# A change to a kernel

A Trainium2 kernel in raw Bass. Each change is traced through the code before it is run; then its result is given, and at the end why.

## The inputs

From the reference program:

~~~python
D_MODEL = 1024
BATCH = 1
SEQ = 1024
DEPTH = 1
DEC_BATCH = 8
DEC_SEQ = 4
PAST_LEN = 4096
PAGE_SIZE = 128
EPS = 1e-6
N_MEM = 256
SSD_HEADS = 8
SSD_HEAD_DIM = 64
SSD_WIDTH = SSD_HEADS * SSD_HEAD_DIM
SSD_GROUPS = 2
SSD_STATE = 128
SSD_CONV = 4
SSD_CHUNK = 128
SSD_CONV_DIM = SSD_WIDTH + 2 * SSD_GROUPS * SSD_STATE
ATT_HEADS = 8
ATT_KV_HEADS = 2
ATT_GROUP = ATT_HEADS // ATT_KV_HEADS
ATT_HEAD_DIM = 64
ATT_WIDTH = ATT_HEADS * ATT_HEAD_DIM
ATT_KV_WIDTH = ATT_KV_HEADS * ATT_HEAD_DIM
WINDOW = 128
ATT_SCALE = ATT_HEAD_DIM ** -0.5
MIX_WIDTH = SSD_WIDTH + ATT_WIDTH
X_HEADS = 4
X_HEAD_DIM = D_MODEL // X_HEADS
X_SCALE = X_HEAD_DIM ** -0.5
D_FF = -(-8 * D_MODEL // (3 * 256)) * 256
IN_SPLITS = (SSD_WIDTH, SSD_CONV_DIM, SSD_HEADS, ATT_WIDTH, ATT_KV_WIDTH, ATT_KV_WIDTH)
IN_DIM = sum(IN_SPLITS)
SPLIT_AT = tuple(int(s) for s in np.cumsum(IN_SPLITS)[:-1])
kernel_name = 'hymba_ssd_swa_sink_memxattn_step'
~~~

The reference program's inputs, by name, type and shape:

~~~text
x_prompt: float32 [1, 1024, 1024]
x_sample: float32 [8, 4, 1024]
state_ssm: float32 [1, 8, 8, 64, 128]
state_conv: float32 [1, 8, 3, 1024]
cache_win_k: float32 [1, 8, 128, 2, 64]
cache_win_v: float32 [1, 8, 128, 2, 64]
cache_mem_k: float32 [1, 8, 256, 4, 256]
cache_mem_v: float32 [1, 8, 256, 4, 256]
mem_prompt: float32 [1, 256, 1024]
g_mix_pre: float32 [1, 1024]
w_in: float32 [1, 1024, 2312]
conv_w: float32 [1, 4, 1024]
conv_b: float32 [1, 1024]
dt_bias: float32 [1, 8]
a_log: float32 [1, 8]
d_skip: float32 [1, 8]
g_ssd_norm: float32 [1, 512]
sinks: float32 [1, 8]
w_out: float32 [1, 1024, 1024]
g_mix_post: float32 [1, 1024]
g_x_pre: float32 [1, 1024]
w_xq: float32 [1, 1024, 1024]
g_mem: float32 [1, 1024]
w_xk: float32 [1, 1024, 1024]
w_xv: float32 [1, 1024, 1024]
w_xo: float32 [1, 1024, 1024]
g_x_post: float32 [1, 1024]
g_ffn_pre: float32 [1, 1024]
w_gate: float32 [1, 1024, 2816]
w_up: float32 [1, 1024, 2816]
w_down: float32 [1, 2816, 1024]
g_ffn_post: float32 [1, 1024]
~~~

## The kernel

This version passes the check below. Parts that the changes do not touch are left out, as marked.

~~~python
from contextlib import ExitStack
import concourse.bass as bass
from concourse import mybir
F32 = mybir.dt.float32
F32R = mybir.dt.float32r
ALU = mybir.AluOpType
ACT = mybir.ActivationFunctionType
ds = bass.ds
P = 128
D = 1024
KT = D // P
SEQ = 1024
# ... lines 13 to 25 left out
EPS = 1e-6
# ... lines 27 to 38 left out
def group_rows(t):
    return NS if t == NCH else P
# ... lines 41 to 155 left out
        at = window(c, 3, halves(3), ())
        for k in range(KT):
            do["memory"](MEM0 + 8 * (c - 6) + k, place(at, k))
def build_mixers(nc, spent, io, mixT, residual, ident, h_hi, h_lo, panels):
    ctx = ExitStack()
    with ctx:
        def sb(name, shape, dt=F32):
            return ctx.enter_context(nc.sbuf_tensor(name, shape, dt))
# ... lines 164 to 199 left out
        mhalf = sb("c_mhalf", [P, 9])
# ... lines 201 to 243 left out
        bank = [ctx.enter_context(nc.psum_tensor(f"bank{n}", [P, 512], F32)) for n in range(8)]
# ... lines 245 to 254 left out
        S = {n: sem(n) for n in names}
# ... lines 256 to 360 left out
        def _(pool):
# ... lines 362 to 430 left out
            def usq(c):
                pool.wait_ge(S["usq_done"], ready(2 * c + 1))
                pool.tensor_tensor(rsu[:], ssu[:], eps[:, 0:2], ALU.add).then_inc(S["um_done"], 1)
                pool.wait_ge(S["um_done"], ready(c))
                pool.tensor_tensor(rsu[:], rsu[:], mhalf[:, 0:2], ALU.pow).then_inc(S["ur_done"], 1)
# ... lines 436 to 449 left out
        def _(act):
# ... lines 451 to 486 left out
            def cv0(c, j0):
                g, i = place(c)
                acc = conv_place(where_of(c))[0]
                for j in range(j0, j0 + 4):
# ... lines 491 to 493 left out
                    act.activation(acc[:, j, :], proj[:, g % 2, j, P * i:P * i + P], ACT.Identity,
                                   bias=convb[:, j:j + 1], scale=convw[:, 0, j:j + 1]).then_inc(S["conv0_done"], 1)
# ... lines 496 to 499 left out
            def gates(c):
                g, i = place(c)
                act.wait_ge(S["zs_done"], ready(c - 1))
                act.activation(tz[:], proj[:, g % 2, T_Z:T_Z + 4, 3 + P * i:3 + P * i + P], ACT.Tanh, scale=0.5).then_inc(S["tanhz_done"], 1)
            def kq(c):
# ... lines 505 to 507 left out
                act.activation(qs[:], proj[:, g % 2, T_Q:T_Q + 4, cols], ACT.Copy, scale=0.125).then_inc(S["qs_done"], 1)
# ... lines 509 to 534 left out
            def usq(c):
                act.wait_ge(S["u_done"], ready(c))
                for q in range(2):
                    act.activation(un[:, 256 * q:256 * q + 256], yt[:, 256 * q:256 * q + 256], ACT.Square,
                                   scale=1.0 / 16, accum_out=ssu[:, q:q + 1]).then_inc(S["usq_done"], 1)
# ... lines 540 to 580 left out
            def start():
# ... lines 582 to 591 left out
                act.activation(convw[:].rearrange("p t k -> p (t k)"), bank[7][:, 0:32], ACT.Copy, scale=0.5).then_inc(S["cols_done"], 1)
                act.activation(convb[:], bank[7][:, 32:40], ACT.Copy, scale=0.5).then_inc(S["cols_done"], 1)
                act.activation(gssd[:], bank[7][:, 40:44], ACT.Copy).then_inc(S["cols_done"], 1)
                act.activation(dna[:, 0:8], nega[:], ACT.Exp).then_inc(S["cols_done"], 1)
                act.activation(dna[:, 8:16], nsink[:], ACT.Copy, scale=-1.0).then_inc(S["cols_done"], 1)
                act.wait_ge(S["cols_done"], ready(4))
                act.activation(nega[:], dna[:, 0:8], ACT.Copy, scale=-1.0).then_inc(S["cols_done"], 1)
# ... lines 599 to 606 left out
        def _(dve):
# ... lines 608 to 629 left out
            def dt_part(d, step):
# ... lines 631 to 635 left out
                if step == 0:
                    dve.wait_ge(S["dtT_done"], ready(2 * d + 1))
                    dve.wait_ge(S["adt_done"], ready(d - 1))
                    dve.tensor_tensor(v3(dx), v3(bank[4][:, 384:408]), bc(dtb[0:rows, :].rearrange("p (o n) -> p o n", o=1), [rows, chunks, 8]),
                                      ALU.add).then_inc(S["dt_steps"], 1)
                    dve.wait_ge(S["dt_steps"], ready(6 * d))
                    dve.scalar_tensor_tensor(v(dna), v(dx), -1.0, v(dx), ALU.mult, ALU.min).then_inc(S["dt_steps"], 1)
                elif step == 1:
                    dve.wait_ge(S["dt_exp"], ready(2 * d))
                    dve.tensor_scalar(v(du), v(de), 1.0, None, ALU.add).then_inc(S["dt_steps"], 1)
                    dve.wait_ge(S["dt_steps"], ready(6 * d + 2))
                    dve.tensor_scalar(v(dv), v(du), -1.0, 1e-30, ALU.add, ALU.max).then_inc(S["dt_steps"], 1)
# ... lines 648 to 651 left out
                else:
# ... lines 653 to 657 left out
                    dve.tensor_tensor(v(dl), v(dl), v(dv), ALU.add).then_inc(S["dt_steps2"], 1)
# ... lines 659 to 667 left out
            def tap(c, t):
# ... lines 669 to 676 left out
                dve.tensor_tensor(acc, acc, tc_, ALU.add).then_inc(S["conv_done"], 1)
# ... lines 678 to 686 left out
            def xc_(c):
# ... lines 688 to 690 left out
                dve.scalar_tensor_tensor(xc[:], tc_, 1.0, acc, ALU.add, ALU.mult).then_inc(S["xc_done"], 1)
# ... lines 692 to 714 left out
            def sc_(c, r):
# ... lines 716 to 719 left out
                for h in range(4):
                    q = 4 * r + h
                    dve.tensor_tensor_reduce(sc[:, h, :], bank[5 + h % 2][:, 256 * (h // 2):256 * (h // 2) + 256], mask[:],
                                             1.0, -3.0e38, ALU.add, ALU.max, mx[:, q:q + 1]).then_inc(S["msk_done"], 1)
# ... lines 724 to 739 left out
            def yd_(c):
# ... lines 741 to 743 left out
                dve.tensor_tensor(yt[:], bank[7][:], yd[:], ALU.add).then_inc(S["t_ydiag"], 1)
            def yo(c):
# ... lines 746 to 752 left out
                dve.tensor_tensor(yt[:], yt[:], un[:], ALU.add).then_inc(S["t_y"], 1)
# ... lines 754 to 756 left out
            def cs(c):
                dve.wait_ge(S["chst_done"], ready(c))
                dve.wait_ge(S["sdec_done"], ready(c))
                dve.tensor_tensor(st[:], bank[2][:], st[:], ALU.add).then_inc(S["state_done"], 1)
# ... lines 761 to 980 left out
def mix_samples(nc, spent, io, mixT, ident, B):
    R = NS
    proj, bank, w = B["proj"], B["bank"], B
# ... lines 984 to 1028 left out
    S, raw_full = w["S"], w["raw_full"]
# ... lines 1030 to 1050 left out
    at = {e: {n: k + 1 for k, n in enumerate(names)} for e, names in order.items()}
# ... lines 1052 to 1056 left out
    def after(e, name):
        return sems[e], at[e][name]
# ... lines 1059 to 1062 left out
    ctm_done, btm_done, stT_pe, stT_done, yoff_done, ch_done, sdec_done, snew_done = (
        sem(n) for n in "s_ctm s_btm s_stTpe s_stT s_yoff s_ch s_sdec s_snew".split())
# ... lines 1065 to 1109 left out
    def _(pool):
# ... lines 1111 to 1150 left out
        pool.tensor_tensor(rsu, ssu, w["eps"][0:R, 0:2], ALU.add).then_inc(*step("pool", "um"))
        pool.wait_ge(*after("pool", "um"))
        pool.tensor_tensor(rsu, rsu, w["mhalf"][0:R, 0:2], ALU.pow).then_inc(*step("pool", "ur"))
    @block.scalar
    def _(act):
# ... lines 1156 to 1188 left out
        act.activation(tz, proj[:, 0, T_Z:T_Z + 4, off:off + R], ACT.Tanh, scale=0.5).then_inc(*step("act", "tz"))
# ... lines 1190 to 1220 left out
        for q in range(2):
            act.activation(un[:, 256 * q:256 * q + 256], yt[:, 256 * q:256 * q + 256], ACT.Square, scale=1.0 / 16,
                           accum_out=ssu[:, q:q + 1]).then_inc(*step("act", f"sq{q}"))
# ... lines 1224 to 1258 left out
    def _(dve):
# ... lines 1260 to 1288 left out
        dve.scalar_tensor_tensor(xc, th, 1.0, acc, ALU.add, ALU.mult).then_inc(*step("dve", "xc"))
        dve.scalar_tensor_tensor(zs, tz, 1.0, proj[:, 0, T_Z:T_Z + 4, off:off + R], ALU.add, ALU.mult).then_inc(*step("dve", "zs"))
# ... lines 1291 to 1323 left out
        for n in range(NB):
# ... lines 1325 to 1334 left out
            dve.tensor_tensor(so[:, s], so[:, s], bank[5][:].rearrange("p (j n) -> p j n", j=4), ALU.add).then_inc(snew_done, 1)
# ... lines 1336 to 1539 left out
def walk(do):
    panel, post, prea, preb, split = do["panel"], do["post"], do["prea"], do["preb"], do["split"]
# ... lines 1542 to 1636 left out
def build_cross(nc, keep, io, xm, x_first, ots, gap, next_hi, next_lo, shared, ffn_raw, F, ident, spent, panels):
    ctx = ExitStack()
    with ctx:
        def sb(name, shape, dt=F32):
            return ctx.enter_context(nc.sbuf_tensor("b_" + name, shape, dt))
        def sem(name):
            return keep.enter_context(nc.semaphore("b_" + name))
# ... lines 1644 to 1648 left out
        ot = [F["ot_last"], xm[:, 0, :].rearrange("p (k n) -> p k n", n=384), ots]
# ... lines 1650 to 1665 left out
        mhalf = gap[:, 640:642]
# ... lines 1667 to 1670 left out
        bank = {n: ctx.enter_context(nc.psum_tensor(f"b_bank{n}", [P, 512], F32)) for n in (0, 1, 4, 5)}
        pair = {n: ctx.enter_context(nc.psum_tensor(f"b_pair{n}", [P, 1024], F32)) for n in (2, 6)}
        mixg = lambda g: xm[:, g, :].rearrange("p (k n) -> p k n", n=384)
        xt = lambda t: (xm[:, t // 3, :] if t > 2 else x_first[:])[:, D * (t % 3):D * (t % 3 + 1)]
        GAIN = dict(w=0, x=1, o=0, f=1)
# ... lines 1676 to 1690 left out
        S = {n: sem(n) for names in owners.values() for n in names.split()}
# ... lines 1692 to 1708 left out
        before = {v: k for k, v in turn.items()}
# ... lines 1710 to 1736 left out
        def _(sp):
# ... lines 1738 to 1751 left out
            for n in range(FIRST["w1"] + 2, NPANELS):
# ... lines 1753 to 1758 left out
                for stage, g in (("w0", 0), ("w1", 1), ("w2", 2)):
                    if n == FIRST[stage] + (4 if g == 2 else 7) if g else n == FIRST["w1"] + 4:
# ... lines 1761 to 1763 left out
                        for i in range(3):
                            t = 3 * g + i
                            sp.dma_start(xt(t)[0:group_rows(t)], io["x"](t)).then_inc(x_full[g], 16)
# ... lines 1767 to 1777 left out
            for t in range(6):
                sp.wait_ge(S["x_done"], ready(posts["o", t]))
                sp.dma_start(F["x_rows"][t], xt(t)).then_inc(x_stored[t // 3], 16)
        @block.gpsimd
        def _(pool):
            credit(pool, "pool")
            pool.memset(mhalf[:, 0:1], -0.5).then_inc(setup, 1)
            pool.memset(mhalf[:, 1:2], -1.0).then_inc(setup, 1)
# ... lines 1786 to 1797 left out
            def stat(n):
# ... lines 1799 to 1801 left out
                pool.tensor_scalar(mstat2[:, s], mstat[:, s, 0:1], 1.0 / D, EPS, ALU.mult, ALU.add).then_inc(S["ms_done"], 1)
                pool.wait_ge(S["ms_done"], ready(n))
                pool.tensor_tensor(mstat[:, s, 1:2], mstat2[:, s], mhalf[:, 0:1], ALU.pow).then_inc(S["rstd_done"], 1)
# ... lines 1805 to 1814 left out
            def split(g):
                if g == 2:
                    pool.wait_ge(S["oplo_done"], ready(part_of("w2", 3)))
                    pool.memset(xt(8), 0.0).then_inc(setup, 1)
                    pool.affine_select(out=rows, in_=rows, compare_op=ALU.is_ge, fill=0.0, base=0,
                                       pattern=[[-TS, NB], [1, NS]], channel_multiplier=0).then_inc(setup, 1)
                    pool.wait_ge(setup, 6)
                    pool.affine_select(out=rows, in_=rows, compare_op=ALU.is_ge, fill=0.0, base=TS - 1,
                                       pattern=[[TS, NB], [-1, NS]], channel_multiplier=0).then_inc(setup, 1)
                    pool.wait_ge(setup, 7)
            def sc(t, hf):
                s, h2 = t % 2, slice(2 * hf, 2 * hf + 2)
                pool.wait_ge(S["exp_done"], ready(2 * t + hf))
                pool.tensor_tensor(ri[:, s, h2], rsum[:, s, h2], bc(mhalf[:, 1:2], [P, 2]), ALU.pow).then_inc(S["ri_done"], 1)
# ... lines 1829 to 1838 left out
            def s_soft():
                pool.wait_ge(S["sexp_done"], ready(0))
                pool.tensor_tensor(sri[:], srs[:], mhalf[:, 1:2], ALU.pow).then_inc(S["spn_done"], 1)
# ... lines 1842 to 1848 left out
        def x_ready(eng, n, t):
            done = [i for (s, u), i in posts.items() if u == t and norms["post", s, u] < n]
            if done:
                eng.wait_ge(S["x_done"], ready(max(done)))
# ... lines 1853 to 1857 left out
        def _(act):
# ... lines 1859 to 1863 left out
            def panel(stage, j, inner):
# ... lines 1865 to 1869 left out
                act.activation(ot[OT_SLOT[stage]][:, j, 0:w], bank[n % 2][:, 0:w], ACT.Copy).then_inc(S["evac_done"], 1)
                if n + 2 < NPANELS:
                    hi(n + 2)
            def split(g):
                name = f"w{g}"
                w = GW[g]
                for i in range(4):
                    act.wait_ge(S["panel_done"], ready(last_panel_before(name)))
                    act.activation(op_hi[slot_of(name)][:, 2 * i:2 * i + 2, 0:w], mixg(g)[:, 2 * i:2 * i + 2, 0:w], ACT.Copy)\
                        .then_inc(S["ophi_done"], 1)
            def post(s, t):
# ... lines 1881 to 1883 left out
                act.wait_ge(S["x_done"], ready(posts[s, t] - 1))
                act.activation(tmp[:], pair[2][:], ACT.Square, accum_out=mstat[:, n % 4, 0:1]).then_inc(S["sq_done"], 1)
            def prea(s, t):
# ... lines 1887 to 1890 left out
                act.activation(hn[:], xt(t), ACT.Square, accum_out=mstat[:, n % 4, 0:1]).then_inc(S["sq_done"], 1)
            def preb(s, t):
# ... lines 1893 to 1903 left out
                act.activation(F["xT"](t), pair[2][:].rearrange("p (k n) -> p k n", k=KT), ACT.Copy).then_inc(xT_done, 1)
                act.activation(F["A_hi"][:, :, P * t:P * t + P], pair[2][:].rearrange("p (k n) -> p k n", k=KT), ACT.Copy)\
                    .then_inc(S["ophi_done"], 1)
            def sc(t, hf):
# ... lines 1908 to 1911 left out
                for h in range(2):
                    ins = act.activation(pm[:, 2 * hf + h], bank[4][:, NMEM * h:NMEM * h + NMEM], ACT.Exp,
                                         bias=nb[:, s, 2 * hf + h:2 * hf + h + 1], scale=1.0 / 16,
                                         accum_out=rsum[:, s, 2 * hf + h:2 * hf + h + 1])
                ins.then_inc(S["exp_done"], 1)
            def pt(t):
                act.wait_ge(S["pT_done"], ready(t))
                act.wait_ge(S["pv_done"], ready(t - 1))
                act.activation(pTs[0], pair[6][:, 0:512].rearrange("p (k n) -> p k n", k=4), ACT.Copy).then_inc(S["pta_done"], 1)
# ... lines 1921 to 1935 left out
            def s_turn():
                act.wait_ge(S["turn_done"], ready(turn["s", 0]))
                act.activation(spT, pair[2][:, 0:256].rearrange("p (m n) -> p m n", m=2), ACT.Copy).then_inc(S["spt_done"], 1)
# ... lines 1939 to 1950 left out
        def _(dve):
# ... lines 1952 to 1961 left out
            def split(g):
                name, w = f"w{g}", GW[g]
                for i in range(4):
                    k = slice(2 * i, 2 * i + 2)
                    dve.wait_ge(S["ophi_done"], ready(part_of(name, i)))
                    dve.tensor_tensor(op_lo[slot_of(name)][:, k, 0:w], mixg(g)[:, k, 0:w],
                                      op_hi[slot_of(name)][:, k, 0:w].bitcast(F32), ALU.subtract).then_inc(S["oplo_done"], 1)
            def post(s, t):
# ... lines 1970 to 1976 left out
                dve.tensor_tensor(xt(t), xt(t), tmp[:], ALU.add).then_inc(S["x_done"], 1)
# ... lines 1978 to 1996 left out
            def mem(kind, i):
                dve.wait_ge(S["turn_done"], ready(turn[kind, i]))
                dve.tensor_copy(mkT[:, :, P * i:P * i + P], pair[2][:].rearrange("p (k n) -> p k n", k=KT)).then_inc(S["memout_done"], 1)
# ... lines 2000 to 2007 left out
            def pt(t):
                dve.wait_ge(S["pT_done"], ready(t))
                dve.wait_ge(S["pv_done"], ready(t - 1))
                dve.tensor_copy(pTs[1], pair[6][:, 512:1024].rearrange("p (k n) -> p k n", k=4)).then_inc(S["ptd_done"], 1)
# ... lines 2012 to 2017 left out
            def k_turn(u):
                dve.wait_ge(S["natT_done"], ready(2 * u + 1))
                dve.wait_ge(S["ss_done"], ready(u - 1))
                dve.tensor_copy(kT[:, 4:8], pair[2][:, 512:1024].rearrange("p (k n) -> p k n", k=4)).then_inc(S["natd_done"], 1)
# ... lines 2022 to 2056 left out
        def _(pe):
# ... lines 2058 to 2073 left out
            def turned(u, srcs):
                pe.wait_ge(*turn_free(u - 1))
                for k, a in enumerate(srcs):
                    ins = pe.transpose(pair[2][:, P * k:P * k + P], a, ident[:])
                ins.then_inc(S["turn_done"], 1)
# ... lines 2079 to 2185 left out
NU = 3 * KT * 6
# ... lines 2187 to 2215 left out
def build_ffn(nc, keep, io, F, begun, ident):
    ctx = ExitStack()
    with ctx:
        def at(name, shape, offset, dt=F32):
            return nc.alloc_sbuf_tensor_at("f_" + name, shape, dt, offset=F["base"] + offset)
        def sem(name):
            return keep.enter_context(nc.semaphore("f_" + name))
        XF, RAW, PAN, OTL, HN, GAIN, TMP, SPARE, SHARED, GAP, NEXT = (F[n] for n in "XF RAW PAN OTL HN GAIN TMP SPARE SHARED GAP NEXT".split())
# ... lines 2224 to 2226 left out
        tmp = at("tmp", [P, D], TMP)
# ... lines 2228 to 2234 left out
        t1 = {p: at(f"t1_{p}", [P, 512], o) for p, o in enumerate((GAP, RAW + 20 * D, OTL + 4 * D, OTL + 6 * D, OTL + 10 * D))}
        t1_of = lambda p: t1[p if p < EARLY else 0]
        early = {p: at(f"c11_{p}", [P, 512], o) for p, o in enumerate((OTL, OTL + 2 * D, OTL + 8 * D, XF + 8 * D))}
# ... lines 2238 to 2240 left out
        tw = {n: at(n, [P, 4, P], o) for n, o in (("T1", HN), ("T2", HN + 2 * D), ("T3", TMP), ("T4", TMP + 2 * D))}
        sg = [at("sg0", [P, 4, 512], GAIN), at("sg1", [P, 4, 512], RAW + 8 * D)]
        uc = at("uc", [P, 3, 512], RAW + 16 * D)
        xs = at("xs", [P, KT, NS], NEXT + 32 * D)
        y4 = at("y4", [P, 256], SPARE)
        sgs = at("sgs", [P, 2, NS], SPARE + D)
# ... lines 2247 to 2252 stand in the diff
                                                                           PAN + 44 * D, 8 * D))]
        in_order = lambda a: a.rearrange("p (e h) n -> p e (h n)", h=2)
        part = lambda h: slice(384 * h, 384 * h + GROUP_A[h])
        held = lambda h, i: (held_at_1[i] if h else held_at_0[i % 3])[:, :, 0:GROUP_A[h]] if i < 9 else in_order(sg[i % 2][:])[:, :, part(h)]
        raw_d = [at(f"raw_d{n}", [P, KT, P], o) for n, o in enumerate((R2, R2 + 4 * D, RAW, RAW + 4 * D))]
        ot_half = [at("ot0", [P, 4, 384], 16 * D), at("ot1", [P, 4, 384], XF)]
        ot = lambda j: ot_half[j // 4][:, j % 4]
        gain_f = at("gain_f", [P, D], XF + 8 * D)
        xrow = [at(f"xrow{n}", [P, D], o) for n, o in enumerate((SHARED + 16 * D, 12 * D, NEXT + 6 * D))]
# ... lines 2262 to 2269 stand in the diff
        raw_full = [sem(f"raw_full{n}") for n in range(2)]
        rawd_full = [sem(f"rawd_full{n}") for n in range(4)]
        held_full = [sem(f"held_full{n}") for n in range(3)]
        next_full = [sem(f"next_full{n}") for n in range(9)]
        xrow_full = [sem(f"xrow_full{n}") for n in range(3)]
        y_stored = [sem(f"y_stored{n}") for n in range(3)]
        a_stored = [sem(f"a_stored{n}") for n in range(2)]
# ... lines 2277 to 2283 stand in the diff
                eng.wait_ge(S[name], n + 1)
        last_of = lambda p: AT[p, "P3"]
        place_of = lambda what, t: USES.index((what, t)) % 2
        def place_free(pe, what, t):
            n = USES.index((what, t)) - 2
# ... lines 2289 to 2291 left out
            if was == "post":
                after(pe, "scaled_done", u - 6)
# ... lines 2294 to 2302 left out
        def square_before(eng, what, t):
            n = SQUARES.index((what, t)) - 1
            if n >= 0:
                was, u = SQUARES[n]
                after(eng, *(("postsq", u - 6) if was == "post" else ("presq", NORMS.index(u))))
        def held_at(i):
            return chunk[i // 2], slice(2 * (i % 2), 2 * (i % 2) + 2)
# ... lines 2310 to 2316 left out
        def splits(s, split):
            for i in first_split.get(s, ()):
                split(0, i)
            for h, i in next_split.get(s, ()):
                split(h, i)
        scope = ExitStack()
        block = scope.enter_context(nc.Block())
        @block.sync
        def _(sp):
# ... lines 2326 to 2333 left out
            def load_held(i):
                after(sp, "alo_done", i - 3)
                sp.wait_ge(a_stored[i % 2], 16 * (i // 2 + 1))
                sp.dma_start(held(0, i), in_order(F["a_rows"][i])[:, :, part(0)]).then_inc(held_full[i % 3], 16)
            def load_next(h, i):
                if h == 2:
                    after(sp, "alo_done", PAIRS // 2 + i)
                elif i < 3:
                    after(sp, "alo_done", 6 + i)
# ... lines 2343 to 2345 left out
            def load_down(n):
                j, c = n // 3 % KT, n % 3
                kt = 2 * UNIT_K[2 * c]
                if n < 4:
                    p = PAIRS - 2 + n // 2
                    after(sp, "lo_done", last_of(p))
                    after(sp, "smp_done", p)
# ... lines 2353 to 2356 left out
            def load_rows(q):
                if q > 2:
                    sp.wait_ge(y_stored[q % 3], 16 * (q // 3))
                sp.dma_start(xrow[q % 3][:], F["x_rows"][POSTS[q]]).then_inc(xrow_full[q % 3], 16)
            def store(q):
                t = POSTS[q]
                after(sp, "x_done", 3 + q)
                sp.dma_start(io["y"](t), xrow[q % 3][0:group_rows(t)]).then_inc(y_stored[q % 3], 16)
# ... lines 2365 to 2368 left out
            for t in (6, 7, 8):
                after(sp, "x_done", t - 6)
# ... lines 2371 to 2378 left out
            for p in range(2, PAIRS):
                after(sp, "lo_done", last_of(p - 2))
                after(sp, "smp_done", p - 2)
                load(p)
                if p == 8:
                    sp.dma_start(gain_f[:], io["g_ffn_post"].rearrange("(o n) -> o n", o=1).broadcast_to([P, D])).then_inc(gain_full, 16)
# ... lines 2385 to 2397 left out
            for n in range(4, NU // 2):
                load_down(n)
                if 6 <= n < 24 and n % 2 == 0:
                    load_next(1, (n - 6) // 2)
                if 24 <= n < 27:
                    load_rows(n - 24)
                if 30 <= n < 48 and n % 2 == 0:
                    load_next(2, (n - 30) // 2)
# ... lines 2406 to 2411 stand in the diff
                store(q)
            for n in range(3):
                sp.wait_ge(y_stored[n], 48)
        @block.gpsimd
        def _(pool):
            pool.memset(mhalf[:], -0.5).then_inc(S["setup"], 1)
# ... lines 2418 to 2422 left out
            def stat(kind, n, used):
# ... lines 2424 to 2426 left out
                pool.tensor_scalar(a[:, 1:2], a[:, 0:1], 1.0 / D, EPS, ALU.mult, ALU.add).then_inc(S[kind + "ms"], 1)
                after(pool, kind + "ms", n)
                after(pool, used, n - 1)
                pool.tensor_tensor(a[:, 2:3], a[:, 1:2], mhalf[:], ALU.pow).then_inc(S[kind + "rs"], 1)
            def s2(t):
                x, cols = F["xT"](t - 4), slice(P * (t - 4), P * (t - 4) + P)
                after(pool, "fs_done", 2 * form_at(t))
                pool.tensor_tensor(full["S2"][:, :, cols], full["S1"][:, :, cols], x[:, 0:4], ALU.subtract).then_inc(S["s2_done"], 1)
            def s4(t):
                x, cols = F["xT"](t - 4), slice(P * (t - 4), P * (t - 4) + P)
                after(pool, "s2_done", form_at(t))
                pool.tensor_tensor(full["S4"][:, :, cols], x[:, 4:8], full["S2"][:, :, cols], ALU.subtract).then_inc(S["s4_done"], 1)
            none = lambda i: None
            do = dict(post=lambda t: stat("post", t - 6, "x_done"), norm=lambda t: stat("pre", NORMS.index(t), "hn_done"), s2=s2, s4=s4,
# ... lines 2441 to 2448 stand in the diff
            def weight(n):
                p, q = SEQUENCE[n]
                if q in ("P1", "P2"):
                    k = slice(0, 4) if q == "P1" else slice(4, 8)
                    if p < EARLY:
                        act.wait_ge(first_full[p % 2], 16 * (p // 2 + 1))
# ... lines 2455 to 2472 left out
            def prepare(n):
                if n < NG:
                    weight(n)
                elif n < NG + NU:
                    unit(n - NG)
            def split(h, i):
                (a, _), k = held_at(i)
                if i > 8:
                    after(act, "am1", i)
                    after(act, "am3", i)
                elif h:
                    act.wait_ge(next_full[i], 16 * h)
                else:
                    act.wait_ge(held_full[i % 3], 16 * (i // 3 + 1))
                after(act, "prod_done", held_free(h, i))
                act.activation(a[:, k, 0:GROUP_A[h]], held(h, i), ACT.Copy).then_inc(S["ahi_done"], 1)
                if h == 2:
                    after(act, "as_done", PAIRS // 2 - 1)
                    act.activation(a[:, k, 256:288], a_s[:, 2 * i:2 * i + 2], ACT.Copy).then_inc(S["as_hi_done"], 1)
            def post(t):
# ... lines 2493 to 2496 left out
                act.activation(junk[:], pair[place_of("post", t)][:], ACT.Square, accum_out=st["post"][:, 0:1]).then_inc(S["postsq"], 1)
            def norm(t):
# ... lines 2499 to 2501 left out
                if t > 5:
                    after(act, "x_done", t - 6)
                act.activation(junk[:], rows_of(t), ACT.Square, accum_out=st["pre"][:, 0:1]).then_inc(S["presq"], 1)
            def turn(t):
                after(act, "turnT", TURNS.index(t))
                src = pair[place_of("turn", t)][:]
# ... lines 2508 to 2513 left out
                cols = slice(P * (t - 4), P * (t - 4) + P)
# ... lines 2515 to 2524 left out
            def evict(n):
# ... lines 2526 to 2538 left out
                elif q == "P4":
                    after(act, "smp_done", p)
                    after(act, "st2_done", p - 1)
                    act.activation(y4[:], y_bank[:, 0:256], ACT.Copy).then_inc(S["y4_done"], 1)
# ... lines 2543 to 2550 left out
            def evict_gate(p):
# ... lines 2552 to 2554 left out
                after(act, "st2_done", p)
                after(act, "as_done", i - 1)
                act.activation(sgs[:], s_bank[:, 0:2 * NS].rearrange("p (e r) -> p e r", e=2), ACT.Silu).then_inc(S["sgs_done"], 1)
            def evict_down(jj):
# ... lines 2559 to 2562 left out
                act.activation(ot(j)[:, 0:GROUP_N[h]], bank[jj % 2][:, 0:GROUP_N[h]], ACT.Copy).then_inc(S["ot_done"], 1)
            def post_down(q):
                r = group_rows(POSTS[q])
                after(act, "postT", 3 + q)
                after(act, "postms", 2 + q)
                act.activation(sq_out[0:r], pair[q % 2][0:r], ACT.Square, accum_out=st["post"][0:r, 0:1]).then_inc(S["postsq"], 1)
# ... lines 2569 to 2574 left out
            for s in range(2 * EARLY, NG + 2):
# ... lines 2576 to 2583 left out
                if s <= NG:
                    splits(s, split)
            for u in range(NU):
                if u % 6 == 0 and u:
                    evict_down(u // 6 - 1)
                prepare(NG + u + 3)
                if u:
# ... lines 2591 to 2599 stand in the diff
            def combine(n):
                p, q = SEQUENCE[n]
                w = raw[p % 2]
                b11, b12, b21, b22 = w[:, 0:4, 0:P], w[:, 0:4, P:2 * P], w[:, 4:8, 0:P], w[:, 4:8, P:2 * P]
                if p and q in ("P6", "P7", "P4"):
                    after(dve, "lo_done", AT[p - 1, dict(P6="P5", P7="P7", P4="P4")[q]])
# ... lines 2606 to 2618 left out
            def lo(n):
                after(dve, "hi_done", n)
                s = n % RING
                if n < NG:
                    p, q = SEQUENCE[n]
                    if q in ("P1", "P2"):
                        k = slice(0, 4) if q == "P1" else slice(4, 8)
# ... lines 2626 to 2643 left out
            def split(h, i):
                x = PAIRS // 2 * h + i
                (a, b), k = held_at(i)
                after(dve, "ahi_done", x)
                if h == 2:
                    after(dve, "as_hi_done", i)
                    dve.tensor_tensor(b[:, k, 256:288], a_s[:, 2 * i:2 * i + 2], a[:, k, 256:288].bitcast(F32), ALU.subtract).then_inc(S["as_lo_done"], 1)
                cols = slice(0, GROUP_A[h])
                dve.tensor_tensor(b[:, k, cols], held(h, i), a[:, k, cols].bitcast(F32), ALU.subtract).then_inc(S["alo_done"], 1)
            def post(t):
                n = t - 6
                after(dve, "postsq", n)
                after(dve, "x_done", n - 1)
                dve.tensor_tensor(tmp[:], pair[place_of("post", t)][:], gain[:, 0], ALU.mult).then_inc(S["scaled_done"], 1)
                after(dve, "scaled_done", n)
                after(dve, "postrs", n)
                dve.scalar_tensor_tensor(rows_of(t), tmp[:], st["post"][:, 2:3], rows_of(t), ALU.mult, ALU.add).then_inc(S["x_done"], 1)
# ... lines 2661 to 2670 left out
            def turn(t):
# ... lines 2672 to 2676 left out
                dve.tensor_tensor(full["S1"][:, :, cols], a21, full["A22"][:, :, cols], ALU.add).then_inc(S["fs_done"], 1)
# ... lines 2678 to 2697 left out
            def out_of(p, q):
                n, i = AT[p, q], p // 2
                to = (lambda b: sg[i % 2][:, b]) if is_gate(p) else (lambda b: uc[:, b - 1])
                if q == "P6":
# ... lines 2702 to 2704 left out
                    dve.tensor_tensor(u2[:], t1_of(p)[:], bank[1][:], ALU.add).then_inc(S["out_done"], 1)
                elif q == "P7":
                    after(dve, "prod_done", n)
                    dve.tensor_tensor(u3[:], t1_of(p)[:], bank[1][:], ALU.add).then_inc(S["out_done"], 1)
                elif q == "P5":
# ... lines 2710 to 2715 left out
                    dve.tensor_tensor(to(3), u3[:], bank[2][:], ALU.add).then_inc(S["out_done"], 1)
# ... lines 2717 to 2719 left out
                elif q == "P3":
                    after(dve, "prod_done", n)
                    dve.tensor_tensor(to(2), u2[:], bank[2][:], ALU.add).then_inc(S["out_done"], 1)
# ... lines 2723 to 2733 left out
            def sample_up(p):
                i = p // 2
                after(dve, "st2_done", p)
                after(dve, "sgs_done", i)
                dve.tensor_tensor(a_s[:, 2 * i:2 * i + 2], sgs[:], s_bank[:, 0:2 * NS].rearrange("p (e r) -> p e r", e=2), ALU.mult)\
                    .then_inc(S["as_done"], 1)
            def post_down(q):
                t = POSTS[q]
                r = group_rows(t)
                after(dve, "postsq", 3 + q)
                after(dve, "x_done", 2 + q)
                dve.wait_ge(gain_full, 16)
                dve.tensor_tensor(scaled[0:r], pair[q % 2][0:r], gain_f[0:r], ALU.mult).then_inc(S["scaled_done"], 1)
                after(dve, "scaled_done", 3 + q)
                after(dve, "postrs", 3 + q)
                dve.wait_ge(xrow_full[q % 3], 16 * (q // 3 + 1))
                dve.scalar_tensor_tensor(xrow[q % 3][0:r], scaled[0:r], st["post"][0:r, 2:3], xrow[q % 3][0:r], ALU.mult, ALU.add)\
                    .then_inc(S["x_done"], 1)
# ... lines 2752 to 2755 left out
            for s in range(2 * EARLY, NG + 2):
# ... lines 2757 to 2766 left out
                if s <= NG:
                    splits(s, split)
            for u in range(NU):
                if u + 3 < NU:
                    lo(NG + u + 3)
                if u:
# ... lines 2773 to 2780 stand in the diff
                p, q = SEQUENCE[n]
                early_one = p < EARLY and q in ("P1", "P2")
                b = acc[q] if p > 3 or not early_one else p
                if p == 4 and q == "P1":
                    after(pe, "first_done", 0)
# ... lines 2786 to 2807 left out
                for k in range(4):
                    for m, (w, f) in enumerate(((ring_hi, f_hi), (ring_hi, f_lo), (ring_lo, f_hi))):
# ... lines 2810 to 2812 left out
            def sample(p):
                after(pe, "xs_done", 0)
                after(pe, "y4_done", p - 1)
# ... lines 2816 to 2818 left out
                ins.then_inc(S["smp_done"], 1)
            def sample_sum(p):
                i = p // 2
                after(pe, "stack_done", 3)
                after(pe, "y4_done", p)
                after(pe, *(("as_done", i - 1) if is_gate(p) else ("sgs_done", i)))
                for e in range(2):
                    ins = pe.matmul(s_bank[:, NS * e:NS * e + NS], y4[:, P * e:P * e + P], stack[:], start=True, stop=True, skip_group_check=True)
                ins.then_inc(S["st2_done"], 1)
            def unit(u):
                h, j, c = unit_of(u)
                n, b = NG + u, bank[(KT * h + j) % 2]
                if c == 0:
                    after(pe, "ot_done", KT * h + j - 2)
# ... lines 2833 to 2838 left out
                after(pe, "alo_done", PAIRS // 2 * h + (k0 + kt - 1) // 2)
                if h == 2:
                    after(pe, "as_lo_done", (k0 + kt - 1) // 2)
                for k in range(kt):
                    a_hi, a_lo = (a[:, (k0 + k) % 4, 0:GROUP_N[h]] for a in chunk[(k0 + k) // 4])
                    for m, (w, a) in enumerate(((ring_hi, a_hi), (ring_hi, a_lo), (ring_lo, a_hi))):
                        ins = pe.matmul(b[:, 0:GROUP_N[h]], w[:, n % RING, k, :], a, start=(c == 0 and k == 0 and m == 0), stop=(c == 5 and k == kt - 1 and m == 2))
                ins.then_inc(S["prod_done"], 1)
            def turned(to, srcs, done):
                for k, a in enumerate(srcs):
                    ins = pe.transpose(to[0:a.shape[-1], P * k:P * k + P], a, ident[:])
                ins.then_inc(S[done], 1)
            def post(t):
                place_free(pe, "post", t)
                c = P * (t - 6)
                turned(pair[place_of("post", t)], [ot_last[:, k, c:c + P] for k in range(KT)], "postT")
            def turn(t):
                place_free(pe, "turn", t)
                after(pe, "hn_done", NORMS.index(t))
                turned(pair[place_of("turn", t)], [hn[t][:, P * k:P * k + P] for k in range(KT)], "turnT")
            def post_down(q):
                t = POSTS[q]
                after(pe, "scaled_done", 3 + q - 2)
                if q == 0:
                    after(pe, "y4_done", PAIRS - 1)
                    after(pe, "as_done", PAIRS // 2 - 1)
                after(pe, "ot_done", KT * (t // 3) + KT - 1)
                c = P * (t % 3)
                turned(pair[q % 2], [ot(k)[:, c:c + group_rows(t)] for k in range(KT)], "postT")
# ... lines 2868 to 2874 left out
                if q == "P4":
                    sample(p)
                elif q == "P3":
                    sample_sum(p)
            for u in range(NU):
# ... lines 2880 to 2887 stand in the diff
        base = -(-nc.sbuf_base // 32) * 32
        xm = keep.enter_context(nc.sbuf_tensor("xm", [P, 3, 3 * D], F32))
        ident = keep.enter_context(nc.sbuf_tensor("ident", [P, P], F32))
        next_hi = keep.enter_context(nc.sbuf_tensor("next_hi", [P, KT, 384], F32R))
        next_lo = keep.enter_context(nc.sbuf_tensor("next_lo", [P, KT, 384], F32R))
        spent = []
        NEXT = 36 * D + 512
        GAP = NEXT + 33 * D
        XF, RAW, PAN = GAP + 3 * D, GAP + 15 * D, GAP + 37 * D
        OTL, GAIN = PAN + 52 * D, PAN + 68 * D
        at = base + PAN
# ... lines 2899 to 2902 left out
        ots = keep.enter_context(nc.sbuf_tensor("ots", [P, KT, 288], F32))
        gap = keep.enter_context(nc.sbuf_tensor("gap", [P, 768], F32))
        x_first = keep.enter_context(nc.sbuf_tensor("x_first", [P, 3 * D], F32))
        cross_raw = keep.enter_context(nc.sbuf_tensor("cross_raw", [P, FT * 2 * P], F32))
        shared = keep.enter_context(nc.sbuf_tensor("shared", [P, FT * P + 2 * D + 512], F32, side="right"))
        SHARED = nc.sbuf_top - base
        place = lambda name, shape, offset, dt=F32: nc.alloc_sbuf_tensor_at(name, shape, dt, offset=base + offset)
        firsts = place("first", [P, 2, KT, P], RAW)
        turned = [place(f"xT{t}", [P, KT, P], RAW + 8 * D + 4 * D * t if t < 3 else SHARED + 16 * D) for t in range(4)]
        x_rows = nc.dram_tensor("x_rows", [9, P, D], F32).ap()
        a_rows = nc.dram_tensor("a_rows", [FT // 2, P, 4, 512], F32).ap()
        F = dict(base=base, NEXT=NEXT, GAP=GAP, XF=XF, RAW=RAW, PAN=PAN, SPARE=PAN + 48 * D, OTL=OTL, HN=PAN + 64 * D, GAIN=GAIN,
                 TMP=PAN + 76 * D, SHARED=SHARED, xm=xm, x_rows=x_rows, a_rows=a_rows, xT=lambda t: turned[t][:], first=lambda p: firsts[:, p % 2],
                 columns=lambda p: io["w_up" if p % 2 else "w_gate"][:, 2 * P * (p // 2):2 * P * (p // 2) + 2 * P],
                 ot_last=place("ot_last", [P, KT, 384], OTL), gain=place("gain", [P, 2, D], GAIN),
# ... lines 2918 to 2929 left out
def _io(nc, arrays):
    io = {}
    for i, name in enumerate(_INS):
# ... lines 2933 to 2950 left out
~~~

## The check

Each version is built for the chip and then run in the instruction-level simulator with its race detector on. The run must end, and the outputs must be finite and agree with the reference within bounds. A version can fail by a data race, a semaphore race, a deadlock, NaN or inf, wrong values, a read of memory that it has not written, or a refusal by the build. The simulator fills memory that was never written with NaN and refuses most reads of bytes that still belong to an earlier tile.

## Change 1, to the kernel above

~~~diff
--- before.py
+++ after.py
@@ -2247,6 +2247,9 @@
         a_s = at("as", [P, FT, NS], SPARE + D + 256)
         stack = at("stack", [P, NS], GAP + 2 * D)
         mhalf = at("mhalf", [P, 1], GAP + 2 * D + 128)
+        most, rest = slice(0, D - P), slice(D - P, D)
+        last_st = [at(f"last_st{n}", [P, 4], GAP + 2 * D + 256 + 32 * n) for n in range(3)]
+        last_scaled = [at(f"last_scaled{n}", [P, D], o) for n, o in enumerate((TMP, OTL, OTL + 4 * D))]
         st = {k: at("st" + k, [P, 3], GAP + 2 * D + 160 + 32 * n) for n, k in enumerate(("pre", "post"))}
         held_at_0 = [at(f"held{n}", [P, 2, 384], OTL + 4 * D * n) for n in range(3)]
         held_at_1 = [at(f"next{n}", [P, 2, 384], o) for n, o in enumerate((OTL, OTL + 4 * D, OTL + 8 * D, R2 + 8 * D, RAW + 16 * D, PAN + 12 * D, PAN + 28 * D,
@@ -2262,8 +2265,11 @@
         sq_out, scaled = at("sq_out", [P, D], HN), at("scaled", [P, D], TMP)
         chunk_at = ((NEXT, NEXT + 16 * D), (PAN, PAN + 6 * D), (NEXT + 10 * D, NEXT + 26 * D), (PAN + 16 * D, PAN + 22 * D), (PAN + 32 * D, PAN + 38 * D), (0, 3 * D))
         chunk = [tuple(at(f"a{n}{e}", [P, 4 if n < 5 else 2, 384], o, F32R) for e, o in zip(("hi", "lo"), two)) for n, two in enumerate(chunk_at)]
-        bank = [ctx.enter_context(nc.psum_tensor(f"f_bank{n}", [P, 512], F32)) for n in range(4)]
+        bank = [ctx.enter_context(nc.psum_tensor(f"f_bank{n}", [P, 512], F32)) for n in range(2)]
+        far = ctx.enter_context(nc.psum_tensor("f_far", [P, 1024], F32))
+        bank += [far[:, 0:512], far[:, 512:1024]]
         pair = [ctx.enter_context(nc.psum_tensor(f"f_pair{n}", [P, 1024], F32)) for n in range(2)]
+        last_pair = (pair[0], pair[1], far)
         y_bank, s_bank = pair[0][:, 0:512], pair[0][:, 512:1024]
         acc = dict(P1=0, P2=0, P6=1, P7=1, P5=2, P3=2, P4=3)
         first_full, x_stored = begun["first_full"], begun["x_stored"]
@@ -2277,7 +2283,7 @@
         gain_full = sem("gain_full")
         names = """setup stack_done postT postsq postms postrs scaled_done x_done presq prems prers hn_done turnT turn_a xs_done
         fs_done s2_done s4_done fhi_done flo_done hi_done lo_done prod_done t1_done first_done t_done out_done silu1 silu3 am1 am3
-        smp_done y4_done st2_done sgs_done as_done ahi_done alo_done as_hi_done as_lo_done ot_done""".split()
+        smp_done y4_done st2_done sgs_done as_done ahi_done alo_done as_hi_done as_lo_done ot_done mostT restT most_sq rest_sq most_ms rest_ms last_rs most_done rest_done""".split()
         S = {n: sem(n) for n in names}
         def after(eng, name, n):
             if n >= 0:
@@ -2406,6 +2412,7 @@
                 if n in (32, 56):
                     for q in range(3):
                         store(3 * (n // 24 - 1) + q)
+                if n in (36, 60):
                     for q in range(3):
                         load_rows(3 * (n // 24) + q)
             for q in range(6, 9):
@@ -2441,8 +2448,19 @@
                       turn=none, weight=none, form=none)
             for s in HEAD:
                 head(s, do)
-            for q in range(9):
+            for q in range(6):
                 stat("post", 3 + q, "x_done")
+            for q in range(3):
+                a = last_st[q][0:group_rows(6 + q)]
+                after(pool, "most_sq", q)
+                pool.tensor_scalar(a[:, 1:2], a[:, 0:1], 1.0 / D, EPS, ALU.mult, ALU.add).then_inc(S["most_ms"], 1)
+            for q in range(3):
+                a = last_st[q][0:group_rows(6 + q)]
+                after(pool, "rest_sq", q)
+                after(pool, "most_ms", q)
+                pool.tensor_tensor(a[:, 2:3], a[:, 1:2], a[:, 2:3], ALU.add).then_inc(S["rest_ms"], 1)
+                after(pool, "rest_ms", q)
+                pool.tensor_tensor(a[:, 3:4], a[:, 2:3], mhalf[0:group_rows(6 + q)], ALU.pow).then_inc(S["last_rs"], 1)
         @block.scalar
         def _(act):
             act.sem_inc(S["hi_done"], 2)
@@ -2591,9 +2609,21 @@
                     splits(NG + u, split)
                 if u in POST_AT:
                     post_down(POST_AT[u])
+                if u >= NU - 5 and u < NU - 2:
+                    q = u - (NU - 5)
+                    r = group_rows(6 + q)
+                    after(act, "mostT", q)
+                    after(act, "postsq", 8)
+                    if q:
+                        after(act, "most_sq", q - 1)
+                    act.activation(sq_out[0:r, most], last_pair[q][0:r, most], ACT.Square, accum_out=last_st[q][0:r, 0:1]).then_inc(S["most_sq"], 1)
             evict_down(3 * KT - 1)
-            for q in range(6, 9):
-                post_down(q)
+            for q in range(3):
+                r = group_rows(6 + q)
+                after(act, "restT", q)
+                if q:
+                    after(act, "rest_sq", q - 1)
+                act.activation(sq_out[0:r, rest], last_pair[q][0:r, rest], ACT.Square, scale=1 / 32, accum_out=last_st[q][0:r, 2:3]).then_inc(S["rest_sq"], 1)
         @block.vector
         def _(dve):
             dve.sem_inc(S["lo_done"], 2)
@@ -2773,8 +2803,21 @@
                     splits(NG + u, split)
                 if u in POST_AT:
                     post_down(POST_AT[u])
-            for q in range(6, 9):
-                post_down(q)
+                if u >= NU - 5 and u < NU - 2:
+                    q = u - (NU - 5)
+                    r = group_rows(6 + q)
+                    after(dve, "most_sq", q)
+                    after(dve, "x_done", 8)
+                    dve.tensor_tensor(last_scaled[q][0:r, most], last_pair[q][0:r, most], gain_f[0:r, most], ALU.mult).then_inc(S["most_done"], 1)
+            for q in range(3):
+                r = group_rows(6 + q)
+                after(dve, "rest_sq", q)
+                dve.tensor_tensor(last_scaled[q][0:r, rest], last_pair[q][0:r, rest], gain_f[0:r, rest], ALU.mult).then_inc(S["rest_done"], 1)
+                after(dve, "rest_done", q)
+                after(dve, "last_rs", q)
+                dve.wait_ge(xrow_full[q], 48)
+                dve.scalar_tensor_tensor(xrow[q][0:r], last_scaled[q][0:r], last_st[q][0:r, 3:4], xrow[q][0:r], ALU.mult, ALU.add)\
+                    .then_inc(S["x_done"], 1)
         @block.tensor
         def _(pe):
             def product(n):
@@ -2880,8 +2923,16 @@
                 if u in POST_AT:
                     post_down(POST_AT[u])
                 unit(u)
-            for q in range(6, 9):
-                post_down(q)
+                if u >= NU - 6 and u < NU - 3:
+                    q = u - (NU - 6)
+                    after(pe, "ot_done", 3 * KT - 2)
+                    after(pe, "scaled_done", 8)
+                    turned(last_pair[q], [ot(k)[:, P * q:P * q + group_rows(6 + q)] for k in range(KT - 1)], "mostT")
+            for q in range(3):
+                after(pe, "ot_done", 3 * KT - 1)
+                after(pe, "most_done", q)
+                r = group_rows(6 + q)
+                pe.transpose(last_pair[q][0:r, rest], ot(KT - 1)[:, P * q:P * q + r], ident[:]).then_inc(S["restT"], 1)
         scope.close()
 def hymba_step(nc, io):
     with ExitStack() as keep:
~~~

### Trace

1. The hunks in order.
 - Hunk 1 adds `most` = 0:896 and `rest` = 896:1024, three `[P, 4]` tiles `last_st` at GAP+2D+256/288/320, and `last_scaled` at TMP, OTL, OTL+4D.
 - Hunk 2 replaces banks 2 and 3 by the halves of `far` and forms `last_pair`.
 - Hunk 3 adds nine semaphores.
 - Hunk 4 moves the `load_rows` calls from n = 32, 56 to 36, 60.
 - Hunk 5 (Pool) cuts the posts to six and adds the split statistics.
 - Hunks 6 and 7 (ACT, DVE) add blocks at u = NU-5..NU-3 and a tail.
 - Hunk 8 (PE) adds `mostT` at u = NU-6..NU-4 and `restT` in the tail.

2. Placement of `last_st`. Offsets are bytes with D = 1024. `XF = GAP + 3 * D` leaves 1024 bytes after GAP+2D. `stack` takes 0..127 (NS = 32), `mhalf` 128..131, `st` 160..171 and 192..203. The new tiles take 256..271, 288..303 and 320..335, so they are disjoint from `stack`, `mhalf` and `st` and end before 1024. Allocations in omitted lines cannot be checked.

3. Placement of `last_scaled`. TMP holds 4D bytes and is the old `scaled`. OTL spans 12D up to HN, and the new tiles take its first 8D. `a_s` starts at SPARE+D+256 and holds 22·32·4 = 2816 bytes, ending at SPARE+4D, which is exactly OTL, so no byte is shared. Is OTL still live? `held_at_1[0]` and `[1]` lie there and serve `load_next(2, i)` for i = 0 and 1, at n = 30 and 32. Their last readers are the h = 2 splits. Units of h = 2 wait for `alo_done` over the whole contraction by c = 5 of j = 0, long before unit 138. The DVE write waits `most_sq`, behind `mostT`, behind those PE waits. The overlap is ordered, including the DMA through `next_full`, ACT and `ahi_done`.

4. PSUM. Two single banks, a double and two doubles make 2+2+4 = 8 banks, in the old order. `bank[2][:]` on an access pattern remains a 512-column view. Each accumulation stays inside one 2 KiB bank, as the Trainium skill's PSUM page requires.

5. PE, NU = 144. At u = 138, `unit(138)` has h = 2, j = 7, c = 0 and accumulates in bank 23 % 2 = 1. Then `after(pe, "ot_done", 22)` needs a count of 23. ACT emits `evict_down(22)` at u = 138, after unit 137, so the wait can be met. The seven transposes read `ot(0)`..`ot(6)`, all evicted. Targets are pair[0] at 138, pair[1] at 139, far at 140. None is bank 1, so the open accumulation keeps its written bits.

6. Are the targets free? `scaled_done` 8 needs nine increments: three early posts and q = 0..5. The last comes from DVE after `postsq` 8, so both readers of pair[0] and pair[1] have finished. For `far`, the up-phase readers on ACT and DVE precede those operations in strict FIFO queues, and the units consumed their products. No reader of banks 2 or 3 appears in the printed down phase.

7. Is there a cycle near the end? ACT at u = 139 prepares unit 142, then waits `mostT` 0, which PE issues after unit 138. Unit 138 was prepared at u = 135. At u = 140 unit 143 is prepared, then `mostT` 1 is awaited, issued after unit 139. DVE at u = 139 runs `lo` for 142 before waiting `most_sq` 0. At u = 141 there is nothing left to prepare. PE's `mostT` never waits for `most_sq`, so progress goes one way.

8. The rest. `evict_down(23)` writes `ot(7)`, which no `mostT` reads. PE waits `ot_done` 23 (count 24) and `most_done` q, then transposes into columns 896:1024. These share a bank with columns 512:895. Could a reader collide? `most_done` q follows `most_sq` q, so ACT and DVE are both out of that bank. The transpose overwrites its columns and leaves the other data. ACT waits `restT` q and DVE waits `rest_sq` q, keeping the engines apart.

9. Statistics. Pool computes a1 = sum/D + EPS. ACT's scale 1/32 before Square gives rest/1024 in a2, which equals rest/D. Pool adds them after waiting both `rest_sq` q and `most_ms` q, then waits `rest_ms` and takes the power into a3. Every column has a writer before its reader. The in-place add has identical input and output elements. All operands of Pool are SBUF.

10. DVE tail. `last_scaled` is written in two parts. The `rest_done` wait covers the second, while the first is covered through `most_done`, PE, `restT`, ACT and `rest_sq`. The multiplier column waits `last_rs`. The first write to TMP waits `x_done` 8, the last read of the old `scaled`. ACT's `sq_out` starts after `postsq` 8 and each later write waits its predecessor; the first rest write uses columns disjoint from the most writes. `gain_f` had its wait in the earlier posts.

11. Final counts. `x_done` has 9 increments before the tail and three more, matching `store(6..8)`, which need 10, 11 and 12. Each `xrow_full` gets three DMAs, 48. At n = 36 the call gives rows 3..5, at n = 60 rows 6..8; integer division still gives 1 and 2. Rows 3 to 5 are used only after `ot_done` 15, beyond unit 95, while panel 36 carries units 72 and 73, so no wait turns back. `load_rows` still waits the right `y_stored`, 16 then 32.

12. Row identity. The new code takes tile 6+q at column P·q, while loads and stores use `POSTS[q]`. They agree only if `POSTS[6:9]` is 6, 7, 8; that definition is left out. Shapes 128, 128 and 32 match the 288 columns evicted for group 2. The semaphore total over the whole kernel also cannot be formed; the growth is nine.

13. Weighing. No printed line yields a fault. The riskiest access is `restT` into a bank just read by two engines, closed by `after(pe, "most_done", q)`. The OTL reuse is closed by the `alo_done` waits of the units. What remains is the unseen order of `POSTS`, which would give wrong values, and unseen allocations. The forecast is a pass.

Verdict before the run: it passes the check (chance of passing: 82 in 100).

### Result

The version passed the check. It also gave the right result on a Trainium2 chip.

## Why change 1 passed

A near version read memory that it had not written, or went out of bounds:

~~~text
RuntimeError: Attempt to read data for sbuf tensor f_last_st2_11373 (id: 149) accessed memory that's potentially conflicting with
  - gap (line 2954, 
~~~

From that version to this one:

~~~diff
--- before.py
+++ after.py
@@ -2452,14 +2452,14 @@
                 stat("post", 3 + q, "x_done")
             for q in range(3):
-                a = last_st[q]
+                a = last_st[q][0:group_rows(6 + q)]
                 after(pool, "most_sq", q)
                 pool.tensor_scalar(a[:, 1:2], a[:, 0:1], 1.0 / D, EPS, ALU.mult, ALU.add).then_inc(S["most_ms"], 1)
             for q in range(3):
-                a = last_st[q]
+                a = last_st[q][0:group_rows(6 + q)]
                 after(pool, "rest_sq", q)
                 after(pool, "most_ms", q)
                 pool.tensor_tensor(a[:, 2:3], a[:, 1:2], a[:, 2:3], ALU.add).then_inc(S["rest_ms"], 1)
                 after(pool, "rest_ms", q)
-                pool.tensor_tensor(a[:, 3:4], a[:, 2:3], mhalf[:], ALU.pow).then_inc(S["last_rs"], 1)
+                pool.tensor_tensor(a[:, 3:4], a[:, 2:3], mhalf[0:group_rows(6 + q)], ALU.pow).then_inc(S["last_rs"], 1)
         @block.scalar
         def _(act):
@@ -2610,6 +2610,6 @@
                 if u in POST_AT:
                     post_down(POST_AT[u])
-                if u >= NU - 3:
-                    q = u - (NU - 3)
+                if u >= NU - 5 and u < NU - 2:
+                    q = u - (NU - 5)
                     r = group_rows(6 + q)
                     after(act, "mostT", q)
@@ -2804,6 +2804,6 @@
                 if u in POST_AT:
                     post_down(POST_AT[u])
-                if u >= NU - 3:
-                    q = u - (NU - 3)
+                if u >= NU - 5 and u < NU - 2:
+                    q = u - (NU - 5)
                     r = group_rows(6 + q)
                     after(dve, "most_sq", q)
@@ -2924,6 +2924,6 @@
                     post_down(POST_AT[u])
                 unit(u)
-                if u >= NU - 4 and u < NU - 1:
-                    q = u - (NU - 4)
+                if u >= NU - 6 and u < NU - 3:
+                    q = u - (NU - 6)
                     after(pe, "ot_done", 3 * KT - 2)
                     after(pe, "scaled_done", 8)
@@ -2931,4 +2931,5 @@
             for q in range(3):
                 after(pe, "ot_done", 3 * KT - 1)
+                after(pe, "most_done", q)
                 r = group_rows(6 + q)
                 pe.transpose(last_pair[q][0:r, rest], ot(KT - 1)[:, P * q:P * q + r], ident[:]).then_inc(S["restT"], 1)
~~~

The place where this version could most easily have broken is the last statistics tile. `group_rows` returns `NS` for tile 8, which is 32 rows against 128. ACT writes `last_st[q][0:r, 0:1]` and `last_st[q][0:r, 2:3]`, so in `last_st2` only partitions 0 to 31 are ever written under that name. The tile lies at GAP+2D+320, in bytes that earlier belonged to `gap`.

The near version used `a = last_st[q]` on Pool. For q = 2 its first `tensor_scalar` reads column 0 on all 128 partitions, 96 of them never written by ACT. The message names `f_last_st2` and `gap`, which pins the tile and the old owner. It does not print the instruction, but ACT and DVE touch only rows 0 to `r` of this tile, and that `tensor_scalar` is Pool's first access to it. `a = last_st[q][0:group_rows(6 + q)]`, with `mhalf` cut to the same rows, keeps all three Pool operations on written rows. DVE reads only `last_st[q][0:r, 3:4]`.

The deciding rule comes from the check and the message: most reads of bytes that still belong to an earlier tile are refused, even where the result is unused. The 96 extra rows feed no output, so they alone would not make the results wrong. The near version differed in more than the rows: its `most` blocks came later, and it lacked `after(pe, "most_done", q)` before `restT`, so PE could write a bank that DVE was still reading. The message does not report that second fault.

The trace in hindsight. The forecast was right. Step 9 decides the case only in part: "Every column has a writer before its reader" speaks of columns, while the real risk lay in the partitions of `last_st2`, 32 written out of 128. Step 12 counts the 32 rows but never sets them against the Pool slice. Step 13 ranks the `restT` bank access as riskiest; its ordering through `most_done` holds, and the near version lacked that wait, but the message points elsewhere.

Steps 2 and 12 left open the unseen allocations, the order in `POSTS` and the semaphore total. The pass settles that the build fits and that the row identity gives right values. Step 6 also relied on printed readers of banks 2 and 3 only; the simulator run reported no conflict there.

To carry over. When scratch tiles are placed over older memory and one group has fewer rows, compare the partition range of each read with the rows its producer writes, intermediate statistics on another engine included.
